# A change to a kernel

A Trainium2 kernel in Tile. Each change is traced through the code before it is run; then its result is given, and at the end why.

## The inputs

From the reference program:

~~~python
D_MODEL = 2048
BATCH = 1
SEQ = 256
DEPTH = 1
CHUNK = 64
D_MIX = D_MODEL
D_ATTN = D_MIX // 2
D_POOL = D_MIX - D_ATTN
HEAD_DIM = 128
N_HEADS = D_ATTN // HEAD_DIM
POOL_WINDOWS = (2, 4, 8, 16)
N_POOL_GROUPS = len(POOL_WINDOWS)
POOL_GROUP_DIM = D_POOL // N_POOL_GROUPS
D_FF = ((8 * D_MODEL // 3 + 127) // 128) * 128
Q_BLOCK = 128
N_MOD = 9
D_IN_PROJ = 3 * D_ATTN + N_HEADS + D_POOL
EPS = 1e-6
kernel_name = "hybrid_fox_pool_macaron_block"
_drawn_inputs = setup_inputs
def setup_inputs(seed: int = 0) -> dict:
    key = jax.random.key(seed)
    ks = jax.random.split(key, 20)
    L = DEPTH
    return {
        "x": _nrm(ks[0], (BATCH, SEQ, D_MODEL), 1.0),
        "c": _nrm(ks[1], (BATCH, D_MODEL), 1.0),
        "w_ada": _nrm(ks[2], (L, D_MODEL, N_MOD * D_MODEL), 0.5 * D_MODEL ** -0.5),
        "b_ada": _nrm(ks[3], (L, N_MOD * D_MODEL), 0.02),
        "ffn1_norm_g": 1.0 + _nrm(ks[4], (L, D_MODEL), 0.05),
        "ffn1_w_in": _nrm(ks[5], (L, D_MODEL, 2 * D_FF), D_MODEL ** -0.5),
        "ffn1_w_out": _nrm(ks[6], (L, D_FF, D_MODEL), D_FF ** -0.5),
        "mix_norm_g": 1.0 + _nrm(ks[7], (L, D_MODEL), 0.05),
        "w_in": _nrm(ks[8], (L, D_MODEL, D_IN_PROJ), D_MODEL ** -0.5),
        "b_forget": jax.random.uniform(ks[9], (L, N_HEADS), jnp.float32, 1.0, 4.0),
        "q_norm_g": 1.0 + _nrm(ks[10], (L, HEAD_DIM), 0.05),
        "k_norm_g": 1.0 + _nrm(ks[11], (L, HEAD_DIM), 0.05),
        "pool_w": _nrm(ks[12], (L, N_POOL_GROUPS, POOL_GROUP_DIM, POOL_GROUP_DIM), POOL_GROUP_DIM ** -0.5),
        "pool_scale": 1.0 + _nrm(ks[13], (L, D_POOL), 0.1),
        "w_out": _nrm(ks[14], (L, D_MIX, D_MODEL), D_MIX ** -0.5),
        "ffn2_norm_g": 1.0 + _nrm(ks[15], (L, D_MODEL), 0.05),
        "ffn2_w_in": _nrm(ks[16], (L, D_MODEL, 2 * D_FF), D_MODEL ** -0.5),
        "ffn2_w_out": _nrm(ks[17], (L, D_FF, D_MODEL), D_FF ** -0.5),
        "final_norm_g": 1.0 + _nrm(ks[18], (D_MODEL,), 0.05),
    }
def setup_inputs(seed=0):
    import zlib
    import numpy as np
    out = dict(_drawn_inputs(seed))
    spreads = {}
    factors = {'b_ada': 2.884,
     'ffn1_norm_g': 7.48,
     'mix_norm_g': 5.109,
     'q_norm_g': 8.0,
     'k_norm_g': 8.0,
     'pool_scale': 2.864,
     'ffn2_norm_g': 7.303}
    for name, (base, spread) in spreads.items():
        noise = np.random.default_rng([zlib.crc32(name.encode()), seed]).standard_normal(out[name].shape)
        drawn = base * np.exp(spread * noise) if base else spread * noise
        out[name] = __import__('jax').numpy.asarray(drawn.astype(out[name].dtype))
    for name, factor in factors.items():
        out[name] = (out[name] * factor).astype(out[name].dtype)
    return out
~~~

## The kernel

This version passes the check below.

~~~python
from contextlib import ExitStack
import numpy as np
import concourse.bass as bass
import concourse.tile as tile
from concourse import mybir
from concourse._compat import with_exitstack
from concourse.masks import make_identity
F32 = mybir.dt.float32
F32R = mybir.dt.float32r
AF = mybir.ActivationFunctionType
ALU = mybir.AluOpType
AX = mybir.AxisListType
P = 128
SEQ = 256
D = 2048
KD = D // P
FF = 5504
KF = FF // P
NH = 8
HD = 128
UT = 8
UN = UT * P
AHEAD, RAW, RADA = 3, 5, 2
SETTLE = 1
LAG = 3
GROUP = 3
RATE1, RATE_OUT1, RATE2 = (0.42, 0.33), (0.36, 0.36), (0.39, 0.2)
RATE_K0, RATE_KQ, RATE_V, RATE_U, RATE_OUT = ((r, r) for r in (0.1, 0.5, 0.25, 0.1, 0.38))
FIRST2 = 8
WINDOWS = (2, 4, 8, 16)
EPS = 1e-6
NEG = -3.0e38
QSCALE = float(HD) ** -0.5
PAD = 16
SH1, SC1, G1, SH2, SC2, G2, SH3, SC3, G3 = range(9)
V_ADA = 0
V_N1, V_N2, V_N3, V_NF = 144, 160, 176, 192
V_PS = 208
V_Q, V_K = 216, 217
V_BF = 218
V_END = 219
@with_exitstack
def block_kernel(ctx, tc, order, xT, cvec, wada, wts, wf, vecs, out):
    nc = tc.nc
    const = ctx.enter_context(tc.tile_pool(name="const", bufs=1))
    big = ctx.enter_context(tc.tile_pool(name="big", bufs=1))
    wpool = ctx.enter_context(tc.tile_pool(name="wpool", bufs=1))
    work = ctx.enter_context(tc.tile_pool(name="work", bufs=2))
    psum = ctx.enter_context(tc.tile_pool(name="psum", bufs=4, space=bass.MemoryType.PSUM))
    def mm_tile():
        return psum.tile([P, 512], F32, tag="mm", name="mm", bufs=4)
    def sm_tile():
        return psum.tile([P, 512], F32, tag="sm", name="sm", bufs=4)
    def pair_tile(shape, dt, name):
        return big.tile(shape, dt, tag="pair", name=name, bufs=44)
    crow1 = wpool.tile([1, D], F32, tag="ada", name="crow1", bufs=RADA)
    nc.sync.dma_start(out=crow1, in_=cvec)
    xs = [const.tile([P, 4, SEQ], F32, name=f"x{i}") for i in range(4)]
    for i in range(4):
        nc.sync.dma_start(out=xs[i], in_=xT[:, 4 * i : 4 * i + 4, :])
    x = [xs[d // 4][:, d % 4, :] for d in range(KD)]
    vec = const.tile([P, V_END], F32, name="vec")
    nc.sync.dma_start(out=vec, in_=vecs)
    ones = const.tile([P, P], F32, name="ones")
    nc.vector.memset(ones, 1.0)
    ident = const.tile([P, P], F32, name="ident")
    make_identity(nc, ident)
    eps_t = const.tile([P, 1], F32, name="eps_t")
    nc.vector.memset(eps_t, EPS)
    mod = [const.tile([P, KD], F32, name=f"mod{s}") for s in range(9)]
    crow = const.tile([P, D], F32, name="crow")
    def ada(section, t):
        r = wpool.tile([P, D], F32, tag="ada", name="ada", bufs=RADA)
        nc.sync.dma_start(out=r, in_=wada[section * KD + t])
        def product():
            nc.vector.scalar_tensor_tensor(
                out=r, in0=r, scalar=1.0, in1=crow, op0=ALU.mult, op1=ALU.mult,
                accum_out=mod[section][:, t : t + 1],
            )
        return product
    def bias_ada(s):
        return vec[:, V_ADA + s * KD : V_ADA + (s + 1) * KD]
    todo = []
    begun = []
    chains = []
    state = {"loaded": 0, "split": 0, "at": UT, "piece": -1, "cur": None, "credit": 0.0, "rate": RATE1}
    ready = []
    def plan_sections(*sections):
        todo.extend((s, t, None) for s in sections for t in range(KD))
    def load_one():
        s, t, then = todo.pop(0)
        begun.append((s, t, state["piece"], ada(s, t), then))
    def end_one():
        _, _, _, product, then = begun.pop(0)
        product()
        if then:
            then()
    def later(*steps):
        chains.append(list(steps))
    def step_chains(most=None):
        if most is None:
            for c in chains:
                c.pop(0)()
            chains[:] = [c for c in chains if c]
        else:
            while len(chains) > most:
                for f in chains.pop(0):
                    f()
    def wanted(p, section, tile_):
        return p[0] == section and (tile_ is None or p[1] == tile_)
    def finish(section, tile_=None):
        while any(wanted(p, section, tile_) for p in todo):
            if len(begun) == RADA:
                end_one()
            load_one()
        while any(wanted(p, section, tile_) for p in begun):
            end_one()
    raws, halves = [], []
    def load_piece():
        if state["loaded"] < wts.shape[0]:
            raw = wpool.tile([P, UN], F32, tag="raw", name="raw", bufs=RAW)
            nc.sync.dma_start(out=raw, in_=wts[state["loaded"]])
            raws.append(raw)
            state["loaded"] += 1
    def split_high():
        if raws:
            wh = wpool.tile([P, UN], F32R, tag="wh", name="wh", bufs=AHEAD + 1)
            nc.scalar.copy(out=wh, in_=raws[0])
            halves.append((raws.pop(0), wh))
    def split_low():
        if halves:
            raw, wh = halves.pop(0)
            wl = wpool.tile([P, UN], F32R, tag="wl", name="wl", bufs=AHEAD)
            nc.vector.tensor_sub(out=wl, in0=raw, in1=wh.bitcast(F32))
            ready.append((wh, wl))
    def next_piece():
        state["piece"] += 1
        if not ready:
            split_low()
        state["cur"] = ready.pop(0)
        state["at"] = 0
        split_high()
        split_low()
        load_piece()
        state["credit"] += state["rate"][0 if todo and todo[0][0] in (SC1, SH1, SC3, SH3) else 1]
        if state["credit"] >= 1.0 and todo and len(begun) < RADA:
            state["credit"] -= 1.0
            load_one()
        state["credit"] = min(state["credit"], 2.0)
        step_chains()
        if begun and state["piece"] - begun[0][2] >= LAG:
            end_one()
    def next_tiles(*tiles):
        n = len(tiles)
        order.extend(tiles)
        if state["at"] == UT:
            next_piece()
        a = state["at"]
        state["at"] += n
        return tuple(w[:, a * P : (a + n) * P] for w in state["cur"])
    def mm3(out_ap, hk, tile_, start, stop, shared=False):
        wh, wl = next_tiles(tile_)
        nc.tensor.matmul(out_ap, lhsT=wh, rhs=hk[:, 0, :], start=start, stop=False, skip_group_check=shared)
        nc.tensor.matmul(out_ap, lhsT=wh, rhs=hk[:, 1, :], start=False, stop=False, skip_group_check=shared)
        nc.tensor.matmul(out_ap, lhsT=wl, rhs=hk[:, 0, :], start=False, stop=stop, skip_group_check=shared)
    def inverse_root(r, v, n, guess, rest):
        def first():
            nc.scalar.activation(guess, v, AF.Abs_reciprocal_sqrt, scale=1.0 / n, bias=eps_t)
        def newton():
            nc.vector.scalar_tensor_tensor(out=rest, in0=v, scalar=n * EPS, in1=guess, op0=ALU.add, op1=ALU.mult)
            nc.vector.scalar_tensor_tensor(out=rest, in0=rest, scalar=-0.5 / n, in1=guess, op0=ALU.mult, op1=ALU.mult)
            nc.vector.scalar_tensor_tensor(out=r, in0=rest, scalar=1.5, in1=guess, op0=ALU.add, op1=ALU.mult)
        return first, newton
    class Stats:
        def __init__(self):
            self.acc = None
            self.parts = None
        def add(self, d):
            t = {}
            def square():
                t["sq"] = work.tile([P, SEQ], F32, tag="act", name="sq", bufs=3)
                nc.scalar.activation(t["sq"], x[d], AF.Square)
            def total():
                if d == KD - 1:
                    self.last = t["sq"]
                elif self.acc is None:
                    self.acc = work.tile([P, SEQ], F32, tag="gf", name="acc", bufs=3)
                    nc.vector.tensor_copy(out=self.acc, in_=t["sq"])
                else:
                    nc.vector.tensor_add(out=self.acc, in0=self.acc, in1=t["sq"])
            later(square, total)
            if d == KD - 1:
                step_chains(0)
        def rms_row(self, meanwhile=None):
            st = sm_tile()
            parts = self.parts or (self.acc, self.last)
            for i, part in enumerate(parts):
                nc.tensor.matmul(st[:, :SEQ], lhsT=ones, rhs=part, start=i == 0, stop=i == len(parts) - 1)
            self.row = work.tile([P, SEQ], F32, tag="rrow", name="rrow", bufs=1)
            guess, rest = (work.tile([P, SEQ], F32, tag="hu", name=n, bufs=3) for n in ("guess", "rest"))
            for step in inverse_root(self.row, st[:, :SEQ], D, guess, rest):
                step()
            if meanwhile:
                meanwhile()
            return self.row
    def make_h(d, rrow, a_col, b_col):
        u = work.tile([P, SEQ], F32, tag="hu", name="hu", bufs=3)
        nc.vector.scalar_tensor_tensor(out=u, in0=x[d], scalar=a_col, in1=rrow, op0=ALU.mult, op1=ALU.mult)
        h = big.tile([P, 2, SEQ], F32R, tag="h", name="h", bufs=16)
        def high():
            nc.scalar.activation(h[:, 0, :], u, AF.Identity, bias=b_col)
        def low():
            nc.vector.scalar_tensor_tensor(
                out=h[:, 1, :], in0=u, scalar=b_col, in1=h[:, 0, :].bitcast(F32), op0=ALU.add, op1=ALU.subtract
            )
        return h, high, low
    scales = {s: const.tile([P, KD], F32, name=f"a{s}") for s in (SC1, SC2, SC3)}
    shifts = {s: const.tile([P, KD], F32, name=f"b{s}") for s in (SC1, SC2, SC3)}
    def scale_shift(s_sc, s_sh, v_norm, c):
        a, b = scales[s_sc][:, c], shifts[s_sc][:, c]
        g = vec[:, v_norm : v_norm + KD][:, c]
        nc.vector.tensor_add(out=a, in0=mod[s_sc][:, c], in1=bias_ada(s_sc)[:, c])
        nc.vector.scalar_tensor_tensor(out=a, in0=a, scalar=1.0, in1=g, op0=ALU.add, op1=ALU.mult)
        nc.vector.tensor_add(out=b, in0=mod[s_sh][:, c], in1=bias_ada(s_sh)[:, c])
    def gate(s, factor):
        g = const.tile([P, KD], F32, name=f"g{s}")
        def column(d):
            finish(s, d)
            c = slice(d, d + 1)
            nc.vector.tensor_scalar(
                out=g[:, c], in0=mod[s][:, c], scalar1=bias_ada(s)[:, c], scalar2=factor, op0=ALU.add, op1=ALU.mult
            )
            return g[:, c]
        return column
    def swiglu(ab, j, g):
        t = {}
        def act():
            t["s"] = work.tile([P, SEQ], F32, tag="act", name="silu", bufs=3)
            nc.scalar.activation(t["s"], ab[:, :SEQ], AF.Silu)
        def product():
            t["g"] = work.tile([P, SEQ], F32, tag="gf", name="gf", bufs=3)
            nc.vector.tensor_mul(out=t["g"], in0=ab[:, SEQ:512], in1=t["s"])
            g[j] = pair_tile([P, 2, SEQ], F32R, f"g{j}")
        def high():
            nc.scalar.copy(out=g[j][:, 0, :], in_=t["g"])
        def low():
            nc.vector.tensor_sub(out=g[j][:, 1, :], in0=t["g"], in1=g[j][:, 0, :].bitcast(F32))
        return act, product, high, low
    def preload_root(after):
        warm = work.tile([P, 1], F32, tag="warm", name="warm")
        nc.scalar.activation(warm, after, AF.Square)
        nc.scalar.activation(warm, warm, AF.Abs_reciprocal_sqrt, bias=1.0)
    def ffn_in(name, h_of, is_ready, group):
        spill, g, finished = {}, [None] * KF, []
        done, visits = [0] * KF, 0
        while min(done) < KD:
            n_ready = max(done)
            while n_ready < KD and is_ready(n_ready):
                n_ready += 1
            j = done.index(min(done))
            if done[j] == n_ready:
                h_of(n_ready)
                n_ready += 1
            if n_ready == KD and visits % 2:
                j = done.index(max(n for n in done if n < KD))
            visits += 1
            n = group if visits == 1 else 1
            pairs, ks = range(j, j + n), range(done[j], n_ready)
            done[j : j + n] = [n_ready] * n
            pts = {j: mm_tile() for j in pairs}
            for k, j, half in (
                [(k, j, half) for k in ks for j in pairs for half in range(2)] if n > 1
                else [(k, j, half) for half in range(2) for k in ks]
            ):
                mm3(
                    pts[j][:, half * SEQ : (half + 1) * SEQ], h_of(k), (name, k, half * KF + j),
                    k == ks[0] and not (n > 1 and half), k == ks[-1], shared=n > 1,
                )
            for j in pairs:
                if ks[0] > 0:
                    nc.vector.tensor_add(out=spill[j], in0=pts[j], in1=spill[j])
                if ks[-1] == KD - 1:
                    step_chains(2)
                    later(*swiglu(pts[j] if ks[0] == 0 else spill[j], j, g))
                    finished.append(j)
                elif ks[0] == 0:
                    spill[j] = pair_tile([P, 512], F32, f"spill{j}")
                    if len(ks) == 1 and j % 5 == 4:
                        nc.vector.tensor_copy(out=spill[j], in_=pts[j])
                    else:
                        nc.scalar.copy(out=spill[j], in_=pts[j])
        step_chains(0)
        preload_root(g[finished[-1]][:, 0, :1].bitcast(F32))
        return g, finished
    def residual_out(name, tiles, numbers, gate_of, after=None, late=None):
        st = Stats()
        pts, gates = {}, {}
        def product(d, ks):
            if d not in pts:
                pts[d], gates[d] = mm_tile(), gate_of(d)
            for i in ks:
                mm3(pts[d][:, :SEQ], tiles[numbers[i]], (name, numbers[i], d), i == 0, i == len(numbers) - 1)
        def end(d):
            nc.vector.scalar_tensor_tensor(
                out=x[d], in0=pts[d][:, :SEQ], scalar=gates[d], in1=x[d], op0=ALU.mult, op1=ALU.add
            )
            st.add(d)
            if after:
                after(d)
        n = len(numbers)
        first = 0
        if late:
            n_late, make = late
            product(0, range(n - n_late))
            make()
            product(1, range(n - n_late))
            for d in range(2):
                product(d, range(n - n_late, n))
                end(d)
            first = 2
        for d in range(first, KD):
            product(d, range(n))
            end(d)
        return st
    def modulated(s_sc, s_sh, v_norm, rrow_of):
        begun_h, rest, whole = {}, {}, {}
        def start(k, wait=True):
            c = slice(k, k + 1)
            begun_h[k], high, low = make_h(k, rrow_of(), scales[s_sc][:, c], shifts[s_sc][:, c])
            if wait:
                rest[k] = [high, low]
                later(lambda: go_on(k, 1), lambda: go_on(k, 0))
            else:
                high()
                rest[k] = [low]
        def go_on(k, left):
            while len(rest[k]) > left:
                rest[k].pop(0)()
            if not rest[k]:
                whole.setdefault(k, state["piece"])
        def modulation(k):
            scale_shift(s_sc, s_sh, v_norm, slice(k, k + 1))
            if rrow_of() is not None:
                start(k)
        def can_start(k):
            return not any(p[:2] in ((s_sc, k), (s_sh, k)) for p in todo + begun)
        def h_of(k):
            finish(s_sc, k)
            finish(s_sh, k)
            for i in range(k, min(k + 3, KD)):
                if i not in begun_h and can_start(i):
                    start(i, False)
                    if i == k:
                        go_on(i, 0)
            for i in (k, k + 1):
                if i in rest:
                    go_on(i, 0)
            return begun_h[k]
        def is_ready(k):
            if k in begun_h:
                return k in whole and state["piece"] - whole[k] >= SETTLE
            return can_start(k)
        for k in range(KD):
            todo.append((s_sc, k, None))
            todo.append((s_sh, k, (lambda k=k: modulation(k))))
        return h_of, is_ready
    by_hand = (mybir.EngineType.DVE, mybir.EngineType.Activation, mybir.EngineType.SP, mybir.EngineType.PE)
    hand = ExitStack()
    hand.enter_context(tc.manual_schedule(engines=set(by_hand)))
    rows = {}
    h1_of, ready1 = modulated(SC1, SH1, V_N1, lambda: rows.get(1))
    plan_sections(G1)
    h2_of, ready2 = modulated(SC2, SH2, V_N2, lambda: rows.get(2))
    plan_sections(G2)
    h3_of, ready3 = modulated(SC3, SH3, V_N3, lambda: rows.get(3))
    plan_sections(G3)
    st = Stats()
    sq4 = [big.tile([P, 2, SEQ], F32, tag="h", name=f"sq{i}", bufs=16) for i in range(8)]
    for i in range(4):
        pt = mm_tile()
        nc.tensor.matmul(pt, lhsT=ones[:1, :], rhs=crow1[:, i * 512 : (i + 1) * 512], start=True, stop=True)
        nc.scalar.activation(crow[:, i * 512 : (i + 1) * 512], pt, AF.Silu)
        for j in range(2):
            nc.scalar.activation(sq4[2 * i + j], xs[i][:, 2 * j : 2 * j + 2, :], AF.Square)
    preload_root(sq4[7][:, 0, :1])
    for i in range(1, 8):
        nc.vector.tensor_add(out=sq4[0], in0=sq4[0], in1=sq4[i])
    st.parts = (sq4[0][:, 0, :], sq4[0][:, 1, :])
    load_one()
    end_one()
    load_one()
    for _ in range(RAW):
        load_piece()
    load_one()
    rows[1] = st.rms_row(end_one)
    h1_of(0)
    load_one()
    step_chains(0)
    for i in range(AHEAD):
        split_high()
        if i:
            split_low()
            load_piece()
    state["credit"] = 1.0
    g, numbers = ffn_in("ffn1_in", h1_of, ready1, 1)
    gate1 = gate(G1, 0.5)
    state["rate"] = RATE_OUT1
    wfc = pair_tile([P, KD, NH], F32, "wfc")
    nc.sync.dma_start(out=wfc, in_=wf)
    st = residual_out("ffn1_out", g, numbers, gate1)
    state["rate"] = RATE_K0
    mask = pair_tile([P, 384], F32, "mask")
    nc.gpsimd.memset(mask, 0.0)
    for o in (0, 256):
        nc.gpsimd.affine_select(
            out=mask[:, o : o + P], in_=mask[:, o : o + P], compare_op=ALU.is_ge, fill=NEG,
            base=0, pattern=[[-1, P]], channel_multiplier=1,
        )
    tri = pair_tile([P, P], F32, "tri")
    nc.gpsimd.memset(tri, 1.0)
    nc.gpsimd.affine_select(
        out=tri, in_=tri, compare_op=ALU.is_ge, fill=0.0, base=0, pattern=[[1, P]], channel_multiplier=-1,
    )
    sels = [pair_tile([NH, 4, P], F32, f"sel{i}") for i in range(2)]
    sel = [sels[h // 4][:, h % 4, :] for h in range(NH)]
    for h in range(NH):
        nc.gpsimd.tensor_copy(out=sel[h], in_=ident[:NH, h : h + 1].to_broadcast([NH, P]))
    inv = pair_tile([P, 4, PAD], F32, "inv")
    nc.gpsimd.memset(inv, 1.0)
    for i, w in enumerate(WINDOWS):
        for t in range(w - 1):
            nc.gpsimd.memset(inv[:, i, t : t + 1], w / (t + 1))
    wf_raw = [pair_tile([P, 4, P], F32, f"wfr{i}") for i in range(4)]
    wf_h = [pair_tile([P, 4, P], F32R, f"wfh{i}") for i in range(4)]
    wf_l = [pair_tile([P, 4, P], F32R, f"wfl{i}") for i in range(4)]
    for i in range(4):
        nc.gpsimd.memset(wf_raw[i], 0.0)
        nc.gpsimd.tensor_copy(out=wf_raw[i][:, :, :NH], in_=wfc[:, 4 * i : 4 * i + 4, :])
    def split_forget(i):
        def high():
            nc.scalar.copy(out=wf_h[i], in_=wf_raw[i])
        def low():
            nc.vector.tensor_sub(out=wf_l[i], in0=wf_raw[i], in1=wf_h[i].bitcast(F32))
        return high, low
    rows[2] = st.rms_row()
    nlf = pair_tile([P, 2, NH], F32, "nlf")
    nlf_row = pair_tile([NH, SEQ], F32, "nlf_row")
    fcol = pair_tile([P, 2, NH], F32, "fcol")
    frow = pair_tile([NH, SEQ], F32, "frow")
    def forget_logits():
        fp = sm_tile()
        for k in range(KD):
            i, j = divmod(k, 4)
            h = h2_of(k)
            nc.tensor.matmul(fp[:, :SEQ], lhsT=wf_h[i][:, j, :], rhs=h[:, 0, :], start=k == 0, stop=False)
            nc.tensor.matmul(fp[:, :SEQ], lhsT=wf_h[i][:, j, :], rhs=h[:, 1, :], start=False, stop=False)
            nc.tensor.matmul(fp[:, :SEQ], lhsT=wf_l[i][:, j, :], rhs=h[:, 0, :], start=False, stop=k == KD - 1)
        b = vec[:NH, V_BF : V_BF + 1]
        zmin = pair_tile([NH, SEQ], F32, "zmin")
        ez = pair_tile([NH, SEQ], F32, "ez")
        def inputs():
            nc.scalar.activation(ez, fp[:NH, :SEQ], AF.Abs, bias=b)
            nc.vector.tensor_scalar(
                out=zmin, in0=fp[:NH, :SEQ], scalar1=b, scalar2=0.0, op0=ALU.add, op1=ALU.min
            )
        def logs():
            nc.scalar.activation(ez, ez, AF.Exp, scale=-1.0)
            nc.scalar.activation(ez, ez, AF.Ln, bias=1.0)
        later(inputs, logs, lambda: nc.vector.tensor_sub(out=nlf_row, in0=ez, in1=zmin))
    def forget_turn():
        tp = sm_tile()
        for tt in range(2):
            nc.tensor.transpose(
                tp[:, tt * NH : (tt + 1) * NH], nlf_row[:, tt * P : (tt + 1) * P], ident[:NH, :NH]
            )
        later(lambda: nc.vector.tensor_copy(out=nlf, in_=tp[:, : 2 * NH].rearrange("p (a b) -> p a b", a=2)))
    def forget_columns():
        fcp = sm_tile()
        nc.tensor.matmul(fcp[:, 0:NH], lhsT=tri, rhs=nlf[:, 0, :], start=True, stop=True)
        nc.tensor.matmul(fcp[:, NH : 2 * NH], lhsT=ones, rhs=nlf[:, 0, :], start=True, stop=False)
        nc.tensor.matmul(fcp[:, NH : 2 * NH], lhsT=tri, rhs=nlf[:, 1, :], start=False, stop=True)
        later(lambda: nc.vector.tensor_copy(out=fcol, in_=fcp[:, : 2 * NH].rearrange("p (a b) -> p a b", a=2)))
    def forget_rows():
        frp = sm_tile()
        for tt in range(2):
            nc.tensor.matmul(
                frp[:NH, tt * P : (tt + 1) * P], lhsT=fcol[:, tt, :], rhs=ident, start=True, stop=True
            )
        later(lambda: nc.vector.tensor_copy(out=frow, in_=frp[:NH, :SEQ]))
    def project(first, between=()):
        pts = [mm_tile() for _ in range(2)]
        between = dict(between)
        for k in range(KD):
            if k in between:
                between[k]()
            h = h2_of(k)
            wh, wl = next_tiles(*(("w_in", k, first + i) for i in range(4)))
            for tt in range(2):
                hh, hl = (h[:, i, tt * P : (tt + 1) * P] for i in range(2))
                nc.tensor.matmul(pts[tt], lhsT=hh, rhs=wh, start=k == 0, stop=False)
                nc.tensor.matmul(pts[tt], lhsT=hl, rhs=wh, start=False, stop=False)
                nc.tensor.matmul(pts[tt], lhsT=hh, rhs=wl, start=False, stop=k == KD - 1)
        return pts
    def norm_heads(pts, name):
        qr = [pair_tile([P, 4, HD], F32, f"qr{name}{tt}") for tt in range(2)]
        ss = work.tile([P, 8], F32, tag="ss", name="ss")
        r, guess, rest = (work.tile([P, 8], F32, tag=n, name=n) for n in ("rs_r", "rs_guess", "rs_rest"))
        def squares(tt):
            nc.scalar.copy(out=qr[tt], in_=pts[tt].rearrange("p (a b) -> p a b", a=4))
            for i in range(4):
                junk = work.tile([P, HD], F32, tag="diag", name="junk")
                nc.scalar.activation(
                    junk, qr[tt][:, i, :], AF.Square, accum_out=ss[:, tt * 4 + i : tt * 4 + i + 1]
                )
        def scale(tt):
            for i in range(4):
                nc.scalar.activation(
                    qr[tt][:, i, :], qr[tt][:, i, :], AF.Copy, scale=r[:, tt * 4 + i : tt * 4 + i + 1]
                )
        later(lambda: squares(0), lambda: squares(1), *inverse_root(r, ss, HD, guess, rest), lambda: scale(0), lambda: scale(1))
        return qr
    def turn_heads(qr, v_col, name):
        halves = [pair_tile([P, 2, SEQ], F32, f"qt{name}{i}") for i in range(2)]
        def half(tt):
            tp = sm_tile()
            for i in range(4):
                nc.tensor.transpose(tp[:, i * P : (i + 1) * P], qr[tt][:, i, :], ident)
            def keep():
                for i in range(2):
                    nc.scalar.activation(
                        halves[i][:, :, tt * P : (tt + 1) * P],
                        tp[:, i * 2 * P : (i + 1) * 2 * P].rearrange("p (a b) -> p a b", a=2),
                        AF.Copy, scale=vec[:, v_col : v_col + 1],
                    )
            return keep
        later(*[half(tt) for tt in range(2)])
        return [halves[i][:, j, :] for i in range(2) for j in range(2)]
    def keep_values(pts, c):
        for tt in range(2):
            v = pair_tile([P, 512], F32, f"v{c}{tt}")
            values.append(v)
            later(lambda v=v, pt=pts[tt]: nc.scalar.copy(out=v, in_=pt))
    mix = [None] * 16
    values, kT, qT = [], [], []
    probs, turned = {}, {}
    parts = (slice(0, P), slice(P, 384))
    def attend1(h):
        fb = sm_tile()
        nc.tensor.matmul(fb[:, :SEQ], lhsT=sel[h], rhs=frow, start=True, stop=True)
        lg = sm_tile()
        nc.tensor.matmul(lg[:, :P], lhsT=qT[h][:, :P], rhs=kT[h][:, :P], start=True, stop=True)
        nc.tensor.matmul(lg[:, P:384], lhsT=qT[h][:, P:], rhs=kT[h], start=True, stop=True)
        lo = pair_tile([P, 384], F32, f"lo{h}")
        mx = work.tile([P, 2], F32, tag="mx", name="mx", bufs=3)
        sums = work.tile([P, 2], F32, tag="sums", name="sums", bufs=3)
        rs = work.tile([P, 2], F32, tag="rs", name="rs", bufs=3)
        def logits():
            nc.vector.scalar_tensor_tensor(
                out=lo[:, :P], in0=fb[:, :P], scalar=fcol[:, 0, h : h + 1], in1=mask[:, :P],
                op0=ALU.subtract, op1=ALU.add,
            )
            nc.vector.scalar_tensor_tensor(
                out=lo[:, P:384], in0=fb[:, :SEQ], scalar=fcol[:, 1, h : h + 1], in1=mask[:, P:384],
                op0=ALU.subtract, op1=ALU.add,
            )
            nc.vector.scalar_tensor_tensor(
                out=lo, in0=lg[:, :384], scalar=QSCALE, in1=lo, op0=ALU.mult, op1=ALU.add
            )
            for tt in range(2):
                nc.vector.reduce_max(out=mx[:, tt : tt + 1], in_=lo[:, parts[tt]], axis=AX.X)
            nc.vector.tensor_scalar_mul(out=mx, in0=mx, scalar1=-1.0)
        def exps():
            for tt in range(2):
                nc.scalar.activation(
                    lo[:, parts[tt]], lo[:, parts[tt]], AF.Exp, bias=mx[:, tt : tt + 1],
                    accum_out=sums[:, tt : tt + 1],
                )
        def scale():
            nc.vector.reciprocal(out=rs, in_=sums)
            for tt in range(2):
                nc.scalar.activation(lo[:, parts[tt]], lo[:, parts[tt]], AF.Copy, scale=rs[:, tt : tt + 1])
        later(logits, exps, scale)
        probs[h] = lo
    def attend2(h):
        tp = sm_tile()
        for i in range(3):
            nc.tensor.transpose(tp[:, i * P : (i + 1) * P], probs[h][:, i * P : (i + 1) * P], ident)
        turned[h] = pair_tile([P, 384], F32, f"pT{h}")
        later(lambda: nc.scalar.copy(out=turned[h], in_=tp[:, :384]))
    def attend3(h):
        c, o = divmod(h, 4)
        hs = slice(o * HD, (o + 1) * HD)
        pT = turned[h]
        av = sm_tile()
        nc.tensor.matmul(av[:, :SEQ], lhsT=values[2 * c][:, hs], rhs=pT[:, :SEQ], start=True, stop=False)
        nc.tensor.matmul(av[:, P:SEQ], lhsT=values[2 * c + 1][:, hs], rhs=pT[:, SEQ:384], start=False, stop=True)
        m = mix[h] = pair_tile([P, 2, SEQ], F32R, f"mix{h}")
        later(
            lambda: nc.scalar.copy(out=m[:, 0, :], in_=av[:, :SEQ]),
            lambda: nc.vector.tensor_sub(out=m[:, 1, :], in0=av[:, :SEQ], in1=m[:, 0, :].bitcast(F32)),
        )
    pooled = {}
    def pool_tile(j):
        pt = mm_tile()
        for k in range(KD):
            mm3(pt[:, :SEQ], h2_of(k), ("w_in", k, 24 + j), k == 0, k == KD - 1)
        gi = j // 2
        u = pair_tile([P, PAD + SEQ], F32, f"u{j}")
        nc.gpsimd.memset(u[:, :PAD], 0.0)
        t = {}
        def means():
            cur, n, w, at = u, PAD + SEQ, 1, 0
            while w < WINDOWS[gi]:
                nxt = pair_tile([P, PAD + SEQ], F32, f"win{j}{w}")
                nc.vector.tensor_add(out=nxt[:, at + w : n], in0=cur[:, at + w : n], in1=cur[:, at : n - w])
                at += w
                cur, w = nxt, 2 * w
            t["pm"] = pair_tile([P, SEQ], F32, f"pm{j}")
            nc.vector.tensor_mul(out=cur[:, PAD : PAD + PAD], in0=cur[:, PAD : PAD + PAD], in1=inv[:, gi, :])
            nc.vector.scalar_tensor_tensor(
                out=t["pm"], in0=cur[:, PAD:], scalar=1.0 / w, in1=u[:, PAD:], op0=ALU.mult, op1=ALU.subtract
            )
            pooled[j] = pair_tile([P, 2, SEQ], F32R, f"pool{j}")
        later(
            lambda: nc.scalar.copy(out=u[:, PAD:], in_=pt[:, :SEQ]),
            means,
            lambda: nc.scalar.copy(out=pooled[j][:, 0, :], in_=t["pm"]),
            lambda: nc.vector.tensor_sub(
                out=pooled[j][:, 1, :], in0=t["pm"], in1=pooled[j][:, 0, :].bitcast(F32)
            ),
        )
    def pool_map(gi):
        for dt in range(2):
            pt = mm_tile()
            for ct in range(2):
                mm3(pt[:, :SEQ], pooled[2 * gi + ct], ("pool", 2 * gi + ct, dt), ct == 0, ct == 1)
            j = 2 * gi + dt
            ps = vec[:, V_PS + j : V_PS + j + 1]
            m = mix[8 + j] = pair_tile([P, 2, SEQ], F32R, f"mix{8 + j}")
            later(
                lambda m=m, pt=pt, ps=ps: nc.scalar.activation(m[:, 0, :], pt[:, :SEQ], AF.Copy, scale=ps),
                lambda m=m, pt=pt, ps=ps: nc.vector.scalar_tensor_tensor(
                    out=m[:, 1, :], in0=pt[:, :SEQ], scalar=ps, in1=m[:, 0, :].bitcast(F32),
                    op0=ALU.mult, op1=ALU.subtract,
                ),
            )
    def do(*calls):
        def run():
            for f, h in calls:
                f(h)
        return run
    k0 = norm_heads(project(8), "k0")
    state["rate"] = RATE_KQ
    later(*[step for i in range(4) for step in split_forget(i)])
    k1 = norm_heads(project(12), "k1")
    kT += turn_heads(k0, V_K, "k0")
    forget_logits()
    q0 = norm_heads(project(0), "q0")
    kT += turn_heads(k1, V_K, "k1")
    forget_turn()
    q1 = norm_heads(project(4), "q1")
    qT += turn_heads(q0, V_Q, "q0")
    forget_columns()
    state["rate"] = RATE_V
    keep_values(project(16, {4: forget_rows, 8: do((attend1, 0)), 12: do((attend1, 1))}), 0)
    qT += turn_heads(q1, V_Q, "q1")
    attend1(2)
    keep_values(project(20, {
        3: do((attend2, 0)), 6: do((attend2, 1), (attend3, 0), (attend1, 3)), 9: do((attend2, 2), (attend3, 1)),
        12: do((attend1, 4), (attend3, 2)), 15: do((attend2, 3)),
    }), 1)
    state["rate"] = RATE_U
    steps = (
        ((attend3, 3), (attend1, 5)), ((attend2, 4),), ((attend3, 4), (attend2, 5), (attend1, 6)), (),
        ((attend3, 5), (attend2, 6), (attend1, 7)), (), ((attend3, 6), (attend2, 7)), ((attend3, 7),),
    )
    for i, j in enumerate((6, 7, 4, 5, 2, 3, 0, 1)):
        pool_tile(j)
        do(*steps[i])()
        if i >= 3 and i % 2:
            pool_map((9 - i) // 2)
    step_chains(0)
    state["rate"] = RATE_OUT
    gate2 = gate(G2, 1.0)
    numbers = (0, 1, 2, 3, 4, 5, 14, 15, 12, 13, 6, 10, 11, 7, 8, 9)
    def last_map():
        pool_map(0)
        step_chains(0)
    st = residual_out("w_out", mix, numbers, gate2, late=(2, last_map))
    for k in range(FIRST2):
        finish(SC3, k)
        finish(SH3, k)
    rows[3] = st.rms_row()
    state["rate"] = RATE2
    g, numbers = ffn_in("ffn2_in", h3_of, ready3, GROUP)
    gate3 = gate(G3, 0.5)
    ys = [big.tile([P, 2, SEQ], F32, tag="h", name=f"y{i}", bufs=16) for i in range(KD // 2)]
    def scaled(d):
        nc.scalar.activation(ys[d // 2][:, d % 2, :], x[d], AF.Copy, scale=vec[:, V_NF + d : V_NF + d + 1])
    st = residual_out("ffn2_out", g, numbers, gate3, after=scaled)
    rrow4 = st.rms_row()
    for i in range(KD // 2):
        nc.vector.tensor_mul(
            out=ys[i], in0=ys[i], in1=rrow4.rearrange("p (a b) -> p a b", a=1).to_broadcast([P, 2, SEQ])
        )
        nc.sync.dma_start(out=out[:, 2 * i : 2 * i + 2, :], in_=ys[i])
    hand.close()
def _tiles(matrices, order):
    tiles = {n: w.reshape(w.shape[0] // P, P, w.shape[1] // P, P) for n, w in matrices.items()}
    out = np.empty((len(order) // UT, P, UT, P), np.float32)
    for i, (n, k, c) in enumerate(order):
        out[i // UT, :, i % UT, :] = tiles[n][k, :, c, :]
    return out.reshape(-1, P, UN)
def _cols(v):
    return np.ascontiguousarray(v.reshape(-1, P).T)
def kernel(**inputs):
    import concourse.bacc as bacc
    from concourse.bass_utils import run_bass_kernel_spmd
    a = {k: np.asarray(v) for k, v in inputs.items()}
    w_in = a["w_in"][0]
    w_qkvu = np.concatenate([w_in[:, :3072], w_in[:, 3080:]], axis=1)
    matrices = {
        "ffn1_in": a["ffn1_w_in"][0], "ffn1_out": a["ffn1_w_out"][0],
        "w_in": w_qkvu, "pool": a["pool_w"][0].reshape(1024, 256), "w_out": a["w_out"][0],
        "ffn2_in": a["ffn2_w_in"][0], "ffn2_out": a["ffn2_w_out"][0],
    }
    n_loads = sum(w.size for w in matrices.values()) // (P * UN)
    wada = np.ascontiguousarray(a["w_ada"][0].T).reshape(144, P, D)
    wf = np.ascontiguousarray(w_in[:, 3072:3080].reshape(KD, P, NH).transpose(1, 0, 2))
    vecs = np.concatenate(
        [
            _cols(a["b_ada"][0]),
            _cols(a["ffn1_norm_g"][0]),
            _cols(a["mix_norm_g"][0]),
            _cols(a["ffn2_norm_g"][0]),
            _cols(a["final_norm_g"]),
            _cols(a["pool_scale"][0]),
            _cols(a["q_norm_g"][0]),
            _cols(a["k_norm_g"][0]),
            np.pad(a["b_forget"][0], (0, P - NH))[:, None],
        ],
        axis=1,
    )
    xT = np.ascontiguousarray(a["x"][0].T.reshape(KD, P, SEQ).transpose(1, 0, 2))
    arrays = {
        "xT": xT, "cvec": a["c"], "wada": wada, "wts": None, "wf": wf,
        "vecs": np.ascontiguousarray(vecs),
    }
    shapes = {n: (n_loads, P, UN) if v is None else v.shape for n, v in arrays.items()}
    nc = bacc.Bacc("TRN2", target_bir_lowering=False, num_devices=1, dynamic_dma_scratch_size=1024)
    args = [nc.dram_tensor(f"in_{n}", shape, F32, kind="ExternalInput").ap() for n, shape in shapes.items()]
    o = nc.dram_tensor("out_0", (P, KD, SEQ), F32, kind="ExternalOutput").ap()
    order = []
    with tile.TileContext(nc, schedule_with_timeline_sim=True) as tc:
        block_kernel(tc, order, *args, o)
    arrays["wts"] = _tiles(matrices, order)
    r = run_bass_kernel_spmd(nc, [{f"in_{n}": v for n, v in arrays.items()}], core_ids=[0])
    got = r.results[0]["out_0"]
    return np.ascontiguousarray(got.transpose(1, 0, 2).reshape(D, SEQ).T)[None]
~~~

## The check

Each version is built for the chip and then run in the instruction-level simulator with its race detector on. The run must end, and the outputs must be finite and agree with the reference within bounds. A version can fail by a data race, a semaphore race, a deadlock, NaN or inf, wrong values, a read of memory that it has not written, or a refusal by the build. The simulator fills memory that was never written with NaN and refuses most reads of bytes that still belong to an earlier tile. Tile gives a tile its slot at its first write; tiles of one tag take their slots in the order in which the code first writes them, while other ready work may be reordered; a deadlock over slots is found when the kernel is built. The race detector takes semaphore waits and drains, with what follows from them, as order. Queue order serves between TensorE's matmuls and transposes, except in the row-tile case below; on another engine it does not order a compute instruction's write after an earlier compute instruction's read, whatever the distance. It also counts as data races, when nothing orders them, two engines on one PSUM bank and 32-partition quadrant, reads included; two matmuls from different row tiles of one tiling mode into one bank and quadrant; and two Pool instructions in which different Q7 cores both read or both write the same 16 partitions, the cores being counted from each operand's start partition. A wait on an engine's compute instruction covers its earlier compute instructions. Most reads of SBUF or PSUM bytes last written under another tensor's name are refused, padding included.

## Change 1, to the kernel above

~~~diff
--- before.py
+++ after.py
@@ -27,6 +27,9 @@
 RATE1, RATE_OUT1, RATE2 = (0.42, 0.33), (0.36, 0.36), (0.39, 0.2)
 RATE_K0, RATE_KQ, RATE_V, RATE_U, RATE_OUT = ((r, r) for r in (0.1, 0.5, 0.25, 0.1, 0.38))
 FIRST2 = 8
+RAW2 = 2
+STATS_AT = 4
+BEGIN2, BEGIN3 = (1, 4, 6, 8, 10, 12, 14), (3, 5, 7)
 WINDOWS = (2, 4, 8, 16)
 EPS = 1e-6
 NEG = -3.0e38
@@ -214,6 +217,27 @@
                 out=h[:, 1, :], in0=u, scalar=b_col, in1=h[:, 0, :].bitcast(F32), op0=ALU.add, op1=ALU.subtract
             )
         return h, high, low
+    def make_raw(d, a_col, b_col):
+        h = big.tile([P, 2, SEQ + 2], F32R, tag="h", name="hraw", bufs=16)
+        b2 = b_col.to_broadcast([P, 2])
+        def high():
+            nc.scalar.activation(h[:, 0, :SEQ], x[d], AF.Copy, scale=a_col)
+            nc.scalar.copy(out=h[:, 0, SEQ:], in_=b2)
+        def low():
+            nc.vector.scalar_tensor_tensor(
+                out=h[:, 1, :SEQ], in0=x[d], scalar=a_col, in1=h[:, 0, :SEQ].bitcast(F32),
+                op0=ALU.mult, op1=ALU.subtract,
+            )
+            nc.vector.tensor_sub(out=h[:, 1, SEQ:], in0=b2, in1=h[:, 0, SEQ:].bitcast(F32))
+        return h, high, low
+    def apply_row(out_, pt, row):
+        b = work.tile([P, 1], F32, tag="rawb", name="rawb", bufs=4)
+        def scale():
+            nc.vector.tensor_mul(out=out_, in0=pt[:, :SEQ], in1=row)
+            nc.vector.tensor_copy(out=b, in_=pt[:, SEQ : SEQ + 1])
+        def shift():
+            nc.scalar.activation(out_, out_, AF.Identity, bias=b)
+        return scale, shift
     scales = {s: const.tile([P, KD], F32, name=f"a{s}") for s in (SC1, SC2, SC3)}
     shifts = {s: const.tile([P, KD], F32, name=f"b{s}") for s in (SC1, SC2, SC3)}
     def scale_shift(s_sc, s_sh, v_norm, c):
@@ -250,9 +274,20 @@
         warm = work.tile([P, 1], F32, tag="warm", name="warm")
         nc.scalar.activation(warm, after, AF.Square)
         nc.scalar.activation(warm, warm, AF.Abs_reciprocal_sqrt, bias=1.0)
-    def ffn_in(name, h_of, is_ready, group):
+    def ffn_in(name, h_of, is_ready, group=1, raw=None):
         spill, g, finished = {}, [None] * KF, []
         done, visits = [0] * KF, 0
+        if raw:
+            raw_of, meanwhile, row = raw
+            for j in range(RAW2):
+                spill[j] = pair_tile([P, 512], F32, f"spill{j}")
+                for half in range(2):
+                    pt = mm_tile()
+                    for k in range(FIRST2):
+                        mm3(pt[:, : SEQ + 2], raw_of(k), (name, k, half * KF + j), k == 0, k == FIRST2 - 1)
+                        meanwhile(j, half, k)
+                    later(*apply_row(spill[j][:, half * SEQ : (half + 1) * SEQ], pt, rows[row]))
+                done[j] = FIRST2
         while min(done) < KD:
             n_ready = max(done)
             while n_ready < KD and is_ready(n_ready):
@@ -322,8 +357,27 @@
             product(d, range(n))
             end(d)
         return st
-    def modulated(s_sc, s_sh, v_norm, rrow_of):
+    def modulated(s_sc, s_sh, v_norm, rrow_of, n_raw=0):
         begun_h, rest, whole = {}, {}, {}
+        raws_, final = {}, set()
+        def begin_raw(k):
+            c = slice(k, k + 1)
+            raws_[k], *steps = make_raw(k, scales[s_sc][:, c], shifts[s_sc][:, c])
+            rest["raw", k] = steps
+            later(lambda: go_on(("raw", k), 1), lambda: go_on(("raw", k), 0))
+        def advance(k):
+            start(k, False)
+            if k:
+                go_on(k - 1, 0)
+        def set_final(k):
+            final.add(k)
+            if k < n_raw and can_start(k):
+                begin_raw(k)
+        def raw_of(k):
+            finish(s_sc, k)
+            finish(s_sh, k)
+            go_on(("raw", k), 0)
+            return raws_[k]
         def start(k, wait=True):
             c = slice(k, k + 1)
             begun_h[k], high, low = make_h(k, rrow_of(), scales[s_sc][:, c], shifts[s_sc][:, c])
@@ -342,6 +396,8 @@
             scale_shift(s_sc, s_sh, v_norm, slice(k, k + 1))
             if rrow_of() is not None:
                 start(k)
+            elif k < n_raw and k in final:
+                begin_raw(k)
         def can_start(k):
             return not any(p[:2] in ((s_sc, k), (s_sh, k)) for p in todo + begun)
         def h_of(k):
@@ -363,16 +419,16 @@
         for k in range(KD):
             todo.append((s_sc, k, None))
             todo.append((s_sh, k, (lambda k=k: modulation(k))))
-        return h_of, is_ready
+        return h_of, is_ready, advance, set_final, raw_of
     by_hand = (mybir.EngineType.DVE, mybir.EngineType.Activation, mybir.EngineType.SP, mybir.EngineType.PE)
     hand = ExitStack()
     hand.enter_context(tc.manual_schedule(engines=set(by_hand)))
     rows = {}
-    h1_of, ready1 = modulated(SC1, SH1, V_N1, lambda: rows.get(1))
+    h1_of, ready1, _, _, _ = modulated(SC1, SH1, V_N1, lambda: rows.get(1))
     plan_sections(G1)
-    h2_of, ready2 = modulated(SC2, SH2, V_N2, lambda: rows.get(2))
+    h2_of, _, advance2, final2, raw2_of = modulated(SC2, SH2, V_N2, lambda: rows.get(2), KD)
     plan_sections(G2)
-    h3_of, ready3 = modulated(SC3, SH3, V_N3, lambda: rows.get(3))
+    h3_of, ready3, advance3, final3, raw3_of = modulated(SC3, SH3, V_N3, lambda: rows.get(3), FIRST2)
     plan_sections(G3)
     st = Stats()
     sq4 = [big.tile([P, 2, SEQ], F32, tag="h", name=f"sq{i}", bufs=16) for i in range(8)]
@@ -402,12 +458,12 @@
             split_low()
             load_piece()
     state["credit"] = 1.0
-    g, numbers = ffn_in("ffn1_in", h1_of, ready1, 1)
+    g, numbers = ffn_in("ffn1_in", h1_of, ready1)
     gate1 = gate(G1, 0.5)
     state["rate"] = RATE_OUT1
     wfc = pair_tile([P, KD, NH], F32, "wfc")
     nc.sync.dma_start(out=wfc, in_=wf)
-    st = residual_out("ffn1_out", g, numbers, gate1)
+    st1 = residual_out("ffn1_out", g, numbers, gate1, after=final2)
     state["rate"] = RATE_K0
     mask = pair_tile([P, 384], F32, "mask")
     nc.gpsimd.memset(mask, 0.0)
@@ -442,7 +498,6 @@
         def low():
             nc.vector.tensor_sub(out=wf_l[i], in0=wf_raw[i], in1=wf_h[i].bitcast(F32))
         return high, low
-    rows[2] = st.rms_row()
     nlf = pair_tile([P, 2, NH], F32, "nlf")
     nlf_row = pair_tile([NH, SEQ], F32, "nlf_row")
     fcol = pair_tile([P, 2, NH], F32, "fcol")
@@ -508,7 +563,7 @@
         def squares(tt):
             nc.scalar.copy(out=qr[tt], in_=pts[tt].rearrange("p (a b) -> p a b", a=4))
             for i in range(4):
-                junk = work.tile([P, HD], F32, tag="diag", name="junk")
+                junk = work.tile([P, HD], F32, tag="junk", name="junk", bufs=1)
                 nc.scalar.activation(
                     junk, qr[tt][:, i, :], AF.Square, accum_out=ss[:, tt * 4 + i : tt * 4 + i + 1]
                 )
@@ -600,10 +655,14 @@
             lambda: nc.vector.tensor_sub(out=m[:, 1, :], in0=av[:, :SEQ], in1=m[:, 0, :].bitcast(F32)),
         )
     pooled = {}
-    def pool_tile(j):
+    def pool_tile(j, raw=None):
         pt = mm_tile()
         for k in range(KD):
-            mm3(pt[:, :SEQ], h2_of(k), ("w_in", k, 24 + j), k == 0, k == KD - 1)
+            if raw:
+                mm3(pt[:, : SEQ + 2], raw2_of(k), ("w_in", k, 24 + j), k == 0, k == KD - 1)
+                raw(k)
+            else:
+                mm3(pt[:, :SEQ], h2_of(k), ("w_in", k, 24 + j), k == 0, k == KD - 1)
         gi = j // 2
         u = pair_tile([P, PAD + SEQ], F32, f"u{j}")
         nc.gpsimd.memset(u[:, :PAD], 0.0)
@@ -621,8 +680,9 @@
                 out=t["pm"], in0=cur[:, PAD:], scalar=1.0 / w, in1=u[:, PAD:], op0=ALU.mult, op1=ALU.subtract
             )
             pooled[j] = pair_tile([P, 2, SEQ], F32R, f"pool{j}")
+        copy = (lambda: nc.scalar.copy(out=u[:, PAD:], in_=pt[:, :SEQ]),)
         later(
-            lambda: nc.scalar.copy(out=u[:, PAD:], in_=pt[:, :SEQ]),
+            *(apply_row(u[:, PAD:], pt, rows[2]) if raw else copy),
             means,
             lambda: nc.scalar.copy(out=pooled[j][:, 0, :], in_=t["pm"]),
             lambda: nc.vector.tensor_sub(
@@ -649,36 +709,45 @@
             for f, h in calls:
                 f(h)
         return run
+    def root2(k):
+        if k == STATS_AT:
+            rows[2] = st1.rms_row()
+    def begin2(k):
+        if k in BEGIN2:
+            advance2(BEGIN2.index(k))
+    pool_tile(6, root2)
+    pool_tile(7, begin2)
     k0 = norm_heads(project(8), "k0")
     state["rate"] = RATE_KQ
     later(*[step for i in range(4) for step in split_forget(i)])
     k1 = norm_heads(project(12), "k1")
     kT += turn_heads(k0, V_K, "k0")
     forget_logits()
-    q0 = norm_heads(project(0), "q0")
+    q0 = norm_heads(project(0, {8: forget_turn, 12: forget_columns}), "q0")
     kT += turn_heads(k1, V_K, "k1")
-    forget_turn()
-    q1 = norm_heads(project(4), "q1")
+    q1 = norm_heads(project(4, {4: forget_rows}), "q1")
     qT += turn_heads(q0, V_Q, "q0")
-    forget_columns()
     state["rate"] = RATE_V
-    keep_values(project(16, {4: forget_rows, 8: do((attend1, 0)), 12: do((attend1, 1))}), 0)
+    keep_values(project(16, {
+        3: do((attend1, 0)), 6: do((attend1, 1)), 9: do((attend2, 0)), 12: do((attend1, 2)), 15: do((attend2, 1)),
+    }), 0)
     qT += turn_heads(q1, V_Q, "q1")
-    attend1(2)
     keep_values(project(20, {
-        3: do((attend2, 0)), 6: do((attend2, 1), (attend3, 0), (attend1, 3)), 9: do((attend2, 2), (attend3, 1)),
-        12: do((attend1, 4), (attend3, 2)), 15: do((attend2, 3)),
+        2: do((attend1, 3)), 4: do((attend3, 0), (attend2, 2)), 6: do((attend1, 4)), 8: do((attend3, 1), (attend2, 3)),
+        10: do((attend1, 5)), 12: do((attend3, 2), (attend2, 4)), 15: do((attend1, 6)),
     }), 1)
     state["rate"] = RATE_U
     steps = (
-        ((attend3, 3), (attend1, 5)), ((attend2, 4),), ((attend3, 4), (attend2, 5), (attend1, 6)), (),
-        ((attend3, 5), (attend2, 6), (attend1, 7)), (), ((attend3, 6), (attend2, 7)), ((attend3, 7),),
+        ((attend3, 3), (attend2, 5)), ((attend1, 7), (attend3, 4)), ((attend2, 6), (attend3, 5)),
+        ((attend2, 7), (attend3, 6)), ((attend3, 7),), (),
     )
-    for i, j in enumerate((6, 7, 4, 5, 2, 3, 0, 1)):
+    for i, j in enumerate((4, 5, 2, 3, 0, 1)):
         pool_tile(j)
         do(*steps[i])()
-        if i >= 3 and i % 2:
-            pool_map((9 - i) // 2)
+        if i == 0:
+            pool_map(3)
+        if i in (3, 5):
+            pool_map((7 - i) // 2)
     step_chains(0)
     state["rate"] = RATE_OUT
     gate2 = gate(G2, 1.0)
@@ -686,13 +755,17 @@
     def last_map():
         pool_map(0)
         step_chains(0)
-    st = residual_out("w_out", mix, numbers, gate2, late=(2, last_map))
-    for k in range(FIRST2):
-        finish(SC3, k)
-        finish(SH3, k)
-    rows[3] = st.rms_row()
+    st2 = residual_out(
+        "w_out", mix, numbers, gate2, late=(2, last_map),
+        after=lambda d: final3(d - KD + FIRST2) if d >= KD - FIRST2 else None,
+    )
+    def root3(j, half, k):
+        if (j, half, k) == (0, 0, STATS_AT):
+            rows[3] = st2.rms_row()
+        if j == RAW2 - 1 and half and k in BEGIN3:
+            advance3(BEGIN3.index(k))
     state["rate"] = RATE2
-    g, numbers = ffn_in("ffn2_in", h3_of, ready3, GROUP)
+    g, numbers = ffn_in("ffn2_in", h3_of, ready3, GROUP, (raw3_of, root3, 3))
     gate3 = gate(G3, 0.5)
     ys = [big.tile([P, 2, SEQ], F32, tag="h", name=f"y{i}", bufs=16) for i in range(KD // 2)]
     def scaled(d):
~~~

### Trace

1. The diff in order.
   - Constants `RAW2`, `STATS_AT`, `BEGIN2`, `BEGIN3` are added.
   - `make_raw` writes `[P, 2, SEQ+2]` F32R tiles in tag `h`: x times the scale column, plus two columns of the shift.
   - `apply_row` adds tag `rawb` (4 buffers) and reads PSUM columns 0..256.
   - `ffn_in` gains a raw phase over pairs 0 and 1.
   - `modulated` gains `advance`, `set_final`, `raw_of`. Both `rms_row` calls move inside later matmul loops, and the `finish(SC3, k)` loop goes.
   - `junk` moves from tag `diag` (2 buffers) to tag `junk` (1).
   - `pool_tile(6)` and `pool_tile(7)` move ahead of the projections, and the attention calls are respaced.

2. Algebra. The old output is W^T(x·a·row + b). The new one is `pt[:, :SEQ]` times `row`, plus `pt[:, SEQ]`, which is W^T b. The `ones` matmul puts the sum on every partition, so `row` holds one value per token on all of them. `low` subtracts `high` from the same product for columns 0..255, and from `b2` for the last two. Every byte that `hk[:, 0, :]` and `hk[:, 1, :]` read is therefore written under that tile's name. The values agree.

3. Operands. The matmul output is 258 fp32 = 1032 bytes, inside one bank; the PSUM page of the Trainium skill allows 512. `scale` has one PSUM input and one SBUF input. `shift` is SBUF in place with a `[P, 1]` bias. All operands start at partition 0, and F32R counts are even. In `pool_tile`, GpSimd touches only `u[:, :PAD]`, in SBUF.

4. Space, since it is near the limit, each tile rounded to 32 bytes.
   - const: 16384+896+512+512+32+576+8192+384+192 = 27680.
   - big before: 16·2048 + 44·2048 = 122880. wpool: 16384+20480+16384+12288 = 65536.
   - work before: act, gf, hu 9216; rrow 1024; warm 64; ss 64; rs_* 192; diag 1024; mx, sums, rs 288: 11872.
   - Sum before: 227968. After: `h` goes 2048 to 2064, rounded 2080, +512; `junk` −512; `rawb` +128: 228096.
   - 224 KiB less the 1024 of scratch that the kernel asks for is 228352. It fits with at most 256 to spare, on this rounding.

5. Can a modulation run after its row exists, so that `start` runs instead of `begin_raw` and `rest["raw", k]` is missing? Count the ada loads. `ffn1_in` has 16·86/8 = 172 pieces. Four loads precede it; 28 more SC1/SH1 loads take about 67 pieces at 0.42, and the rest at 0.33 give about 35, total 67. `ffn1_out` has 86 pieces at 0.36, about 31, total 98. Section 2 ends at load 80, so it is complete well before `rows[2]`, and all 16 raws begin from `final2`.
   For section 3 the first eight pairs end at load 112. K0 (12 pieces) adds 1, KQ (24) adds 12, V (16) adds 4, U about 1, w_out (32 at 0.38) about 12: about 128 before `rows[3]`. The removed `finish` loop is covered with margin. `set_final` and `modulation` exclude one another: whichever comes second begins the raw, once.

6. Slots of tag `h`. The 16 raws take all 16, after h1's readers in `ffn1_in`. In `pool_tile(7)`, `begin2` at k = 1 calls `advance2(0)`, whose first write needs raw 0's slot; PE's last read of raw 0 was issued at k = 0. At k = 4, 6, ..., 14 the entries 1..6 need raws 1..6, already read. ACT waits only on earlier PE work, which needs only raws written earlier: no cycle. In section 3, eight raws plus h 0..2 leave slots free, and later ones follow the raws' reads.

7. Statistics. `acc` (gf) and `last` (act) now live until k = 4 of the next loop. No `act` or `gf` tile is first written in between: only raw chains run. `rms_row` uses its own `sm` bank, so the open `mm` group keeps its bits. `rows` uses tag `rrow` with one buffer; row 1's readers end in `ffn1_in`, and row 2's end with h2. `apply_row` takes `rows[2]` after `pool_tile(6)`'s loop, and `rows[3]` after (0, 0, 4), so both exist.

8. The raw phase of `ffn_in`. All earlier tile counts are multiples of 8, so each half is one piece. Each `pt` is released at the next piece by `scale`. The grouped visit takes j = 2, 3, 4, three banks; pair 1's last `scale` comes in that visit's first `next_piece`, before its matmuls. `done` is 8 for j = 0, 1, so those later run k = 8..15 and add into `spill`; `shift` was emitted by the second piece of a visit lasting at least 6. The first write of `g[j]` is `high`, after `product` has read `spill`, so 44 pair slots suffice for 43 pairs.

9. Respaced attention; one piece is two k of `project`. attend1(0) at 3: logits at 4, exps 6, scale 8; attend2(0) at 9. A middle case, attend1(4) at 6 of `project(20)`: qT from q1 is kept at k = 0 and 2; scale at 10, attend2(4) at 12. The last, attend1(7) after pool 5: logits and exps in pool 2, scale in pool 3, attend2(7) after it, attend3(7) after pool 0. The values of c = 0 are copied at k = 0, attend3(0) is at 4. For the forget chain: nlf_row at 4, turn at 8, columns at 12, rows at 4 of `project(4)`, frow ready before 3 of `project(16)`.
   At most three `sm` tiles are live (for example turn half 1, fb and lg at k = 2).

10. Pool order. `pool_map(3)` uses tiles long finished. `pool_map(2)` at i = 3: tile 5's four steps fall in the two pieces each of pools 2 and 3, just complete. `pool_map(1)` at i = 5 has tile 3's four steps in pools 0 and 1. Tiles 0 and 1 are drained by `step_chains(0)`. The `mm` peak is four. Live pair tiles stay within roughly 32 of 44.

11. `hu` has three buffers: advance leaves one low pending, and h2_of(5) adds u7 beside u6 before go_on releases 6. `junk` is written by ACT alone and never read; Tile orders the reuse. These close.

12. Weighing. No step leads to a failure. The riskiest new access is the first write of h2 tile 0 into a raw slot in `pool_tile(7)`; `mm3(pt[:, : SEQ + 2], raw2_of(k), ...)` standing before `raw(k)` closes it. The thin space margin is the remaining doubt. The forecast is a pass.

Verdict before the run: it passes the check (chance of passing: 83 in 100).

### Result

The version passed the check.

## Why change 1 passed

A near version deadlocked:

~~~text
DeadlockException: Deadlock detected!
Tile hu_9330 (needed by I-9331, InstTensorScalarPtr from kernel.py::211) is waiting for a slot of tag 'hu' (without tag= or offset=, a tile's tag is its name) of pool 'work' (bufs=3); all of that tag's slots are held by hu_9290, hu_9302, hu_9311.
Tile raw_9374 (needed by I-9375, InstDMACopy from kernel.py::125) is waiting for a slot of tag 'raw' (without tag= or offset=, a tile's tag is its name) of pool 'wpool' (bufs=5); all of that tag's slots are held by raw_9087, raw_9198, raw_9240, raw_9276, raw_9321.
If the tiles on a line above must be live at the same time, raise bufs= for their tag or give some of them another tag.
[cut]
~~~

From that version to this one:

~~~diff
--- before.py
+++ after.py
@@ -366,4 +366,8 @@
             rest["raw", k] = steps
             later(lambda: go_on(("raw", k), 1), lambda: go_on(("raw", k), 0))
+        def advance(k):
+            start(k, False)
+            if k:
+                go_on(k - 1, 0)
         def set_final(k):
             final.add(k)
@@ -416,5 +420,5 @@
             todo.append((s_sc, k, None))
             todo.append((s_sh, k, (lambda k=k: modulation(k))))
-        return h_of, is_ready, start, set_final, raw_of
+        return h_of, is_ready, advance, set_final, raw_of
     by_hand = (mybir.EngineType.DVE, mybir.EngineType.Activation, mybir.EngineType.SP, mybir.EngineType.PE)
     hand = ExitStack()
@@ -423,7 +427,7 @@
     h1_of, ready1, _, _, _ = modulated(SC1, SH1, V_N1, lambda: rows.get(1))
     plan_sections(G1)
-    h2_of, _, start2, final2, raw2_of = modulated(SC2, SH2, V_N2, lambda: rows.get(2), KD)
+    h2_of, _, advance2, final2, raw2_of = modulated(SC2, SH2, V_N2, lambda: rows.get(2), KD)
     plan_sections(G2)
-    h3_of, ready3, start3, final3, raw3_of = modulated(SC3, SH3, V_N3, lambda: rows.get(3), FIRST2)
+    h3_of, ready3, advance3, final3, raw3_of = modulated(SC3, SH3, V_N3, lambda: rows.get(3), FIRST2)
     plan_sections(G3)
     st = Stats()
@@ -711,5 +715,5 @@
     def begin2(k):
         if k in BEGIN2:
-            start2(BEGIN2.index(k))
+            advance2(BEGIN2.index(k))
     pool_tile(6, root2)
     pool_tile(7, begin2)
@@ -760,5 +764,5 @@
             rows[3] = st2.rms_row()
         if j == RAW2 - 1 and half and k in BEGIN3:
-            start3(BEGIN3.index(k))
+            advance3(BEGIN3.index(k))
     state["rate"] = RATE2
     g, numbers = ffn_in("ffn2_in", h3_of, ready3, GROUP, (raw3_of, root3, 3))
~~~

The change could most easily have broken at tag `hu` (three buffers) in `pool_tile(7)`. In `make_h` a `u` keeps its slot until its `low`, which the code emits later. What keeps this right is `advance`: `start(k, False)` emits `high` at once, and `go_on(k - 1, 0)` emits the previous `low`, so at most two `u` tiles are live.

The near version bound the name to plain `start`, whose `wait=True` leaves `high` and `low` to `later`, and inside this loop chains step only in `next_piece`. In `pool_tile(7)` pieces begin at k = 0 and 8. The calls at k = 1, 4 and 6 fill the three slots. The piece at k = 8 emits only their `high` steps, then the call at k = 8 writes a fourth `u`. Its slot frees only after a `low` that stands later in the same DVE program order.

The message agrees: an `hu` tile for I-9331, `InstTensorScalarPtr`, finds all three slots held. It does not name the call; this one is likely. The `raw` line likely follows, since `split_low` queues on DVE behind it. The deciding rule is the code's: by-hand order with `bufs=3`. The message confirms it.

On a chip. No chip run of this version is shown, and a pass in the simulator leaves that open.

The trace in hindsight. Step 11 decided it: "advance leaves one low pending" against three `hu` buffers, the count that the near version exceeded. Its second count holds: `BEGIN2` has seven entries, so tiles 0 to 6 are begun, and `h2_of(5)` adds u7 beside u6, two live. No step's conclusion is false, but the premise of step 8, "All earlier tile counts are multiples of 8", is not exact: one `pool_map` takes 4 tiles, and only the four together, 16, leave `ffn2_in` aligned to a piece. Recounted: the space sums 227968 and 228096 against 228352, the 172 pieces, the loads 67, 98 and about 128, and the attention pieces. "roughly 32 of 44" and "The `mm` peak is four" in step 10 stand without a shown count. The pass settles the thin space margin for this build. Step 12 put the greatest risk on the raw slot of tag `h`; the near run shows `hu` was the tighter one.

To carry over. When calls that take a slot of a small tag are placed inside a matmul loop, count how many fall between two points where the deferred releasing steps are emitted, and check that the release stands before the write that needs the slot on the same hand-ordered engine.
